# Feed-forward first projection (ff1) on the tensor engine issued as two 256-token matmul streams per PSUM bank

A Trainium2 kernel in raw Bass, reviewed for correctness before it was run.

## The reference

~~~python
import jax, jax.numpy as jnp
from jax import lax
import numpy as np
D_MODEL = 1024
BATCH = 1
SEQ = 512
DEPTH = 2
A_WIDTH = 512
A_GROUPS = 8
A_CHUNK = 128
B_HEADS = 8
B_NOPE = 64
B_ROPE = 32
B_VDIM = 64
B_QK = B_NOPE + B_ROPE
B_Q_LORA = 384
B_KV_LORA = 256
Q_BLOCK = 128
ROPE_BASE = 10000.0
C_HEADS = 8
C_DK = 64
C_DV = 64
C_CONV = 4
C_CHUNK = 64
C_QKV = C_HEADS * (2 * C_DK + C_DV)
C_Z = C_HEADS * C_DV
N_BRANCH = 3
BRANCH_WIDTH = 512
D_FF = 4 * D_MODEL
EPS = 1e-6
SPLIT_SIZES = (A_WIDTH, A_WIDTH, B_Q_LORA, B_KV_LORA, B_ROPE, C_QKV, C_Z, C_HEADS, C_HEADS, N_BRANCH * D_MODEL)
D_IN = 2 * A_WIDTH + B_Q_LORA + B_KV_LORA + B_ROPE + C_QKV + C_Z + 2 * C_HEADS + N_BRANCH * D_MODEL
kernel_name = "hybrid_gated_gmlp_mla_deltanet"
def rms_norm(x, g):
    xf = x.astype(jnp.float32)
    y = xf * lax.rsqrt(jnp.mean(xf * xf, axis=-1, keepdims=True) + EPS)
    return (y * g.astype(jnp.float32)).astype(x.dtype)
def l2_normalize(x):
    xf = x.astype(jnp.float32)
    return xf * lax.rsqrt(jnp.sum(xf * xf, axis=-1, keepdims=True) + EPS)
def rope_tables(positions):
    half = B_ROPE // 2
    inv_freq = 1.0 / (ROPE_BASE ** (jnp.arange(half, dtype=jnp.float32) / half))
    ang = positions.astype(jnp.float32)[..., None] * inv_freq
    return jnp.cos(ang)[:, :, None, :], jnp.sin(ang)[:, :, None, :]
def rope_tail(x, cos, sin):
    half = B_ROPE // 2
    x_pass = x[..., :B_NOPE]
    x1 = x[..., B_NOPE:B_NOPE + half].astype(jnp.float32)
    x2 = x[..., B_NOPE + half:].astype(jnp.float32)
    rot = jnp.concatenate([x1 * cos - x2 * sin, x1 * sin + x2 * cos], axis=-1)
    return jnp.concatenate([x_pass, rot.astype(x.dtype)], axis=-1)
def spatial_gating_branch(a_u, a_v, sgu_norm_g, w_s, b_s):
    b, s, _ = a_u.shape
    n = s // A_CHUNK
    u = jax.nn.gelu(a_u, approximate=False)
    v = rms_norm(jax.nn.gelu(a_v, approximate=False), sgu_norm_g)
    vg = v.reshape(b, n, A_CHUNK, A_GROUPS, A_WIDTH // A_GROUPS)
    tril = jnp.tril(jnp.ones((A_CHUNK, A_CHUNK), dtype=bool))
    w = jnp.where(tril[None], w_s, jnp.zeros_like(w_s))
    sv = jnp.einsum('gts,bnsgc->bntgc', w, vg) + b_s.T[:, :, None]
    return u * sv.reshape(b, s, A_WIDTH)
def causal_block_attention(q, k, v):
    b, s, h, dq = q.shape
    nb = s // Q_BLOCK
    qb = q.reshape(b, nb, Q_BLOCK, h, dq).transpose(1, 0, 2, 3, 4)
    key_pos = jnp.arange(s)
    scale = dq ** -0.5
    def one_block(args):
        q_blk, i = args
        q_pos = i * Q_BLOCK + jnp.arange(Q_BLOCK)
        sc = jnp.einsum('bqhd,bkhd->bhqk', q_blk, k, preferred_element_type=jnp.float32) * scale
        sc = jnp.where(key_pos[None, :] <= q_pos[:, None], sc, -jnp.inf)
        p = jax.nn.softmax(sc, axis=-1)
        return jnp.einsum('bhqk,bkhv->bqhv', p.astype(v.dtype), v)
    out = lax.map(one_block, (qb, jnp.arange(nb)))
    return out.transpose(1, 0, 2, 3, 4).reshape(b, s, h, v.shape[-1])
def mla_branch(q_lat, kv_lat, k_rope, cos, sin, q_lat_norm_g, w_q_up, kv_lat_norm_g, w_kv_up, q_norm_g, k_norm_g):
    b, s, _ = q_lat.shape
    q = (rms_norm(q_lat, q_lat_norm_g) @ w_q_up).reshape(b, s, B_HEADS, B_QK)
    kv = (rms_norm(kv_lat, kv_lat_norm_g) @ w_kv_up).reshape(b, s, B_HEADS, B_NOPE + B_VDIM)
    k_nope, v = kv[..., :B_NOPE], kv[..., B_NOPE:]
    k = jnp.concatenate([k_nope, jnp.broadcast_to(k_rope[:, :, None, :], (b, s, B_HEADS, B_ROPE))], axis=-1)
    q = rope_tail(rms_norm(q, q_norm_g), cos, sin)
    k = rope_tail(rms_norm(k, k_norm_g), cos, sin)
    o = causal_block_attention(q, k, v)
    return o.reshape(b, s, B_HEADS * B_VDIM)
def causal_depthwise_conv(x, w):
    c = x.shape[-1]
    return lax.conv_general_dilated(x, w[:, None, :].astype(x.dtype), window_strides=(1,),
                                    padding=[(C_CONV - 1, 0)], dimension_numbers=('NWC', 'WIO', 'NWC'),
                                    feature_group_count=c)
def chunked_gated_delta_rule(q, k, v, g, beta):
    b, s, h, dk = q.shape
    dv = v.shape[-1]
    n = s // C_CHUNK
    q = q * (dk ** -0.5)
    def chunk(x):
        return x.reshape(b, n, C_CHUNK, h, -1).transpose(0, 3, 1, 2, 4)
    qc, kc, vc = chunk(q), chunk(k), chunk(v)
    gc = jnp.cumsum(g.reshape(b, n, C_CHUNK, h).transpose(0, 3, 1, 2), axis=-1)
    bc = beta.reshape(b, n, C_CHUNK, h).transpose(0, 3, 1, 2)
    tril = jnp.tril(jnp.ones((C_CHUNK, C_CHUNK), dtype=bool))
    strict = jnp.tril(jnp.ones((C_CHUNK, C_CHUNK), dtype=bool), -1)
    diff = gc[..., :, None] - gc[..., None, :]
    decay = jnp.exp(jnp.where(tril, diff, -jnp.inf))
    k_beta = kc * bc[..., None]
    v_beta = vc * bc[..., None]
    lower = jnp.where(strict, jnp.einsum('bhncd,bhnsd->bhncs', k_beta, kc) * decay, 0.0)
    a_mat = lower + jnp.eye(C_CHUNK, dtype=lower.dtype)
    rhs = jnp.concatenate([v_beta, k_beta * jnp.exp(gc)[..., None]], axis=-1)
    sol = lax.linalg.triangular_solve(a_mat, rhs, left_side=True, lower=True, unit_diagonal=True)
    u, w = sol[..., :dv], sol[..., dv:]
    intra = jnp.where(tril, jnp.einsum('bhncd,bhnsd->bhncs', qc, kc) * decay, 0.0)
    xs = tuple(jnp.moveaxis(t, 2, 0) for t in (qc, kc, u, w, intra, gc))
    def step(state, inp):
        q_i, k_i, u_i, w_i, a_i, g_i = inp
        v_new = u_i - jnp.einsum('bhck,bhkv->bhcv', w_i, state)
        o = (jnp.einsum('bhck,bhkv->bhcv', q_i * jnp.exp(g_i)[..., None], state)
             + jnp.einsum('bhcs,bhsv->bhcv', a_i, v_new))
        g_last = g_i[..., -1]
        state = (state * jnp.exp(g_last)[..., None, None]
                 + jnp.einsum('bhck,bhcv->bhkv', k_i * jnp.exp(g_last[..., None] - g_i)[..., None], v_new))
        return state, o
    state0 = jnp.zeros((b, h, dk, dv), dtype=jnp.float32)
    _, o = lax.scan(step, state0, xs)
    return o.transpose(1, 0, 3, 2, 4).reshape(b, s, h, dv)
def gated_deltanet_branch(c_qkv, c_z, c_b, c_a, conv_w, a_log, dt_bias, o_norm_g):
    b, s, _ = c_qkv.shape
    qkv = jax.nn.silu(causal_depthwise_conv(c_qkv, conv_w))
    q, k, v = jnp.split(qkv, [C_HEADS * C_DK, 2 * C_HEADS * C_DK], axis=-1)
    q = l2_normalize(q.reshape(b, s, C_HEADS, C_DK))
    k = l2_normalize(k.reshape(b, s, C_HEADS, C_DK))
    v = v.reshape(b, s, C_HEADS, C_DV).astype(jnp.float32)
    beta = jax.nn.sigmoid(c_b.astype(jnp.float32))
    g = -jnp.exp(a_log.astype(jnp.float32)) * jax.nn.softplus(c_a.astype(jnp.float32) + dt_bias.astype(jnp.float32))
    o = chunked_gated_delta_rule(q, k, v, g, beta)
    o = rms_norm(o, o_norm_g) * jax.nn.silu(c_z.reshape(b, s, C_HEADS, C_DV).astype(jnp.float32))
    return o.reshape(b, s, C_HEADS * C_DV).astype(c_qkv.dtype)
def setup_inputs(seed: int = 0) -> dict:
    key = jax.random.key(seed)
    ks = jax.random.split(key, 24)
    f32 = jnp.float32
    def nrm(k, shape, scale):
        return jax.random.normal(k, shape, f32) * scale
    def gain(k, shape):
        return 1.0 + 0.02 * jax.random.normal(k, shape, f32)
    x = jax.random.normal(ks[0], (BATCH, SEQ, D_MODEL), f32)
    offset = jax.random.randint(ks[1], (BATCH, 1), 0, 4096, dtype=jnp.int32)
    positions = offset + jnp.arange(SEQ, dtype=jnp.int32)[None, :]
    dt = jnp.exp(jax.random.uniform(ks[15], (DEPTH, C_HEADS), f32) * (jnp.log(0.1) - jnp.log(0.001)) + jnp.log(0.001))
    return {
        "x": x,
        "positions": positions,
        "norm1_g": gain(ks[2], (DEPTH, D_MODEL)),
        "w_in": nrm(ks[3], (DEPTH, D_MODEL, D_IN), D_MODEL ** -0.5),
        "sgu_norm_g": gain(ks[4], (DEPTH, A_WIDTH)),
        "w_spatial": nrm(ks[5], (DEPTH, A_GROUPS, A_CHUNK, A_CHUNK), A_CHUNK ** -0.5),
        "b_spatial": gain(ks[6], (DEPTH, A_GROUPS, A_CHUNK)),
        "q_lat_norm_g": gain(ks[7], (DEPTH, B_Q_LORA)),
        "w_q_up": nrm(ks[8], (DEPTH, B_Q_LORA, B_HEADS * B_QK), B_Q_LORA ** -0.5),
        "kv_lat_norm_g": gain(ks[9], (DEPTH, B_KV_LORA)),
        "w_kv_up": nrm(ks[10], (DEPTH, B_KV_LORA, B_HEADS * (B_NOPE + B_VDIM)), B_KV_LORA ** -0.5),
        "q_norm_g": gain(ks[11], (DEPTH, B_QK)),
        "k_norm_g": gain(ks[12], (DEPTH, B_QK)),
        "conv_w": nrm(ks[13], (DEPTH, C_CONV, C_QKV), C_CONV ** -0.5),
        "a_log": jnp.log(jax.random.uniform(ks[14], (DEPTH, C_HEADS), f32, 1.0, 16.0)),
        "dt_bias": dt + jnp.log(-jnp.expm1(-dt)),
        "o_norm_g": gain(ks[16], (DEPTH, C_DV)),
        "w_branch": nrm(ks[17], (DEPTH, N_BRANCH, BRANCH_WIDTH, D_MODEL), BRANCH_WIDTH ** -0.5),
        "w_out": nrm(ks[18], (DEPTH, D_MODEL, D_MODEL), D_MODEL ** -0.5),
        "norm2_g": gain(ks[19], (DEPTH, D_MODEL)),
        "w_ff1": nrm(ks[20], (DEPTH, D_MODEL, D_FF), D_MODEL ** -0.5),
        "w_ff2": nrm(ks[21], (DEPTH, D_FF, D_MODEL), D_FF ** -0.5),
    }
def reference(x, positions, norm1_g, w_in, sgu_norm_g, w_spatial, b_spatial, q_lat_norm_g, w_q_up,
              kv_lat_norm_g, w_kv_up, q_norm_g, k_norm_g, conv_w, a_log, dt_bias, o_norm_g,
              w_branch, w_out, norm2_g, w_ff1, w_ff2):
    b, s, d = x.shape
    cos, sin = rope_tables(positions)
    split_points = [int(c) for c in np.cumsum(SPLIT_SIZES)[:-1]]
    for l in range(DEPTH):
        h = rms_norm(x, norm1_g[l])
        proj = h @ w_in[l]
        a_u, a_v, q_lat, kv_lat, k_rope, c_qkv, c_z, c_b, c_a, gates = jnp.split(proj, split_points, axis=-1)
        y_a = spatial_gating_branch(a_u, a_v, sgu_norm_g[l], w_spatial[l], b_spatial[l])
        y_b = mla_branch(q_lat, kv_lat, k_rope, cos, sin, q_lat_norm_g[l], w_q_up[l],
                         kv_lat_norm_g[l], w_kv_up[l], q_norm_g[l], k_norm_g[l])
        y_c = gated_deltanet_branch(c_qkv, c_z, c_b, c_a, conv_w[l], a_log[l], dt_bias[l], o_norm_g[l])
        branches = jnp.stack([y_a, y_b, y_c], axis=2)
        y = jnp.einsum('bsnc,ncd->bsnd', branches, w_branch[l])
        gate = jax.nn.sigmoid(gates.reshape(b, s, N_BRANCH, d))
        merged = jnp.einsum('bsnd,bsnd->bsd', gate, y)
        x = x + merged @ w_out[l]
        h2 = rms_norm(x, norm2_g[l])
        x = x + jnp.square(jax.nn.relu(h2 @ w_ff1[l])) @ w_ff2[l]
    return x
_drawn_inputs = setup_inputs
def setup_inputs(seed=0):
    import zlib
    import numpy as np
    out = dict(_drawn_inputs(seed))
    spreads = {}
    factors = {'norm1_g': 2.69,
     'sgu_norm_g': 8.0,
     'b_spatial': 6.48,
     'q_lat_norm_g': 8.0,
     'kv_lat_norm_g': 8.0,
     'q_norm_g': 8.0,
     'k_norm_g': 8.0,
     'o_norm_g': 6.561}
    for name, (base, spread) in spreads.items():
        noise = np.random.default_rng([zlib.crc32(name.encode()), seed]).standard_normal(out[name].shape)
        drawn = base * np.exp(spread * noise) if base else spread * noise
        out[name] = __import__('jax').numpy.asarray(drawn.astype(out[name].dtype))
    for name, factor in factors.items():
        out[name] = (out[name] * factor).astype(out[name].dtype)
    return out
~~~

## The kernel before

This version passed the check below.

Parts that the change does not touch are left out, as marked.

~~~python
from contextlib import ExitStack
import numpy as np
import concourse.bass as bass
from concourse import mybir
F32 = mybir.dt.float32
F32R = mybir.dt.float32r
I32 = mybir.dt.int32
ALU = mybir.AluOpType
ACT = mybir.ActivationFunctionType
AX = mybir.AxisListType
P = 128
DEPTH = 2
SEQ = 512
D = 1024
TT = SEQ // P
KD = D // P
A_WIDTH, A_GROUPS = 512, 8
HEADS = 8
PAIRS = HEADS // 2
NOPE, ROPE, VDIM = 64, 32, 64
QK = NOPE + ROPE
Q_LORA, KV_LORA = 384, 256
CHUNK, CDIM = 64, 64
CHUNKS = SEQ // CHUNK
CONV = 4
FF = 4 * D
EPS = 1e-6
ROPE_BASE = 10000.0
NEG = -1.0e30
A_U, A_V = 0, 512
Q_LAT = 1024
KV_LAT = Q_LAT + Q_LORA
K_ROPE = KV_LAT + KV_LORA
C_Q = K_ROPE + ROPE
C_K, C_V = C_Q + 512, C_Q + 1024
C_Z = C_Q + 1536
C_B = C_Z + 512
C_A = C_B + HEADS
GATES = C_A + HEADS
D_IN = GATES + 3 * D
MISC_A, MISC_B, MISC_ROPE = 0, 32, 64
def chains(step):
    return [(par, step - par) for par in range(2) if 0 <= step - par < CHUNKS]
TILES = (
# ... lines 45 to 51 left out
TILE_NO = {t: n for n, t in enumerate(TILES)}
# ... lines 53 to 66 left out
UNITS = unit_order()
UNIT_NO = {u: n for n, u in enumerate(UNITS)}
U = len(UNITS)
UCOLS = 1024
RAW, RING = 2, 4
FF0 = UNIT_NO[("ff1", 0)]
GROUPS, TURN = 8, 11
LEAD = FF0 + 4
SPLITS = LEAD + (GROUPS - 1) * TURN + 7
FF_LOADS = LEAD + 4 * (GROUPS - 1)
PLACES = ("p1", "f0", "p2", "f1", "p5", "p6", "f2", "p7", "p3", "f3", "p4")
LATE_PLACES = ("p1", "f0", "p2", "f1", "p5", "p6", "f2", "f3", "p7", "p3", "p4")
LAST_PLACES = ("p1", "p2", "p5", "p6", "p7", "p4", "p3")
# ... lines 80 to 88 left out
CST = {}
# ... lines 90 to 94 left out
NCST = _at
NCST_F32 = CST["pair"][0]
LOW, STACK = 32, 32 + HEADS
FRONT, BACK = 1664, 348
PRM = {}
# ... lines 100 to 104 left out
NPRM = _at
ROUND = 1.5 * 2.0 ** 23
TWO_PI = (6.28125, 8117 * 2.0 ** -22, 2 * np.pi - 6.28125 - 8117 * 2.0 ** -22)
ROPE_STEPS = 16
# ... lines 109 to 140 left out
def hybrid_trunk(nc, stream, params, x, positions, constants, out):
    with ExitStack() as ctx:
        def sb(name, shape, dt=F32):
            return ctx.enter_context(nc.sbuf_tensor(name, shape, dt))
        def sem(name):
            return ctx.enter_context(nc.semaphore(name))
        krope, trig = sb("krope", [P, TT, ROPE]), sb("trig", [P, 2, TT, ROPE // 2])
        sb("front", [P, (FRONT - 1536) // 4])
        hHi, hLo = sb("hHi", [P, KD, SEQ], F32R), sb("hLo", [P, KD, SEQ], F32R)
        wraw = sb("wraw", [P, RAW, UCOLS])
        wHi, wLo = sb("wHi", [P, RING, UCOLS], F32R), sb("wLo", [P, RING, UCOLS], F32R)
        cst, prm = sb("cst", [P, NCST_F32]), sb("prm", [P, NPRM])
        bsp2, lowrow = sb("bsp2", [2 * HEADS, P]), sb("lowrow", [2 * HEADS, 1])
# ... lines 154 to 167 left out
        def at(kib, name, shape, dt=F32):
            with ExitStack() as below:
                if kib:
                    below.enter_context(nc.sbuf_tensor(f"below_{name}", [P, kib * 256], F32))
                return below.enter_context(nc.sbuf_tensor(name, shape, dt))
# ... lines 173 to 218 left out
        ps = ctx.enter_context(nc.psum_tensor("ps", [P, 8, 512], F32))
# ... lines 220 to 298 left out
        Y = 6
        HEAD_BANKS = (0, 0, 2, 0, 4, 2, 4, 6)
# ... lines 301 to 308 left out
        def halves(half):
            return np.s_[half * 512:(half + 1) * 512]
        def tile_home(n):
            return ps[:, 4 + n] if n in (2, 3) else bank_of(n)
        RECTIFIED, MIXED, LOW_DONE, LOW_MIXED = 1, 2, 3, 4
        def vector_count(layer, n, step):
            return layer * per.vector_tile + n // 4 * 14 + (0, 3, 6, 10)[n % 4] + step
        SQUARED, HIGH_DONE, HIGH_MIXED = 1, 2, 3
# ... lines 317 to 321 left out
        ADDED = ("p1", "p2", "p5", "p6", "p7", "p3", "p4")
# ... lines 323 to 328 left out
        def _(sp):
# ... lines 330 to 388 left out
            final = DEPTH - 1
            def store(t, tokens, half):
                cols = np.s_[half * 512:(half + 1) * 512]
                sp.dma_start(out[t * P:(t + tokens) * P, cols].rearrange("(t p) d -> p t d", p=P), y[:, t:t + tokens, cols]).then_inc(out_stored, 16)
            last = GROUPS - 1
            sp.wait_ge(corner_added, added_count(final, last, "p2"))
# ... lines 395 to 399 left out
            for i in range(2):
                sp.wait_ge(corner_added, added_count(final, last, "p3", i))
                store(i, 1, 1)
        @block.gpsimd
        def _(pool):
            def high(slot, loads):
                pool.wait_ge(raw_loaded[slot % RAW], 16 * loads)
                pool.sem_inc(split_begun, 1)
                nc.gpsimd.tensor_scalar(wHi[:, slot], wraw[:, slot % RAW], 1.0, 0.0, ALU.mult, ALU.add).then_inc(unit_high, 1)
            def low(slot, done_before):
                pool.wait_ge(unit_high, done_before + 1)
                nc.gpsimd.tensor_tensor(wLo[:, slot], wraw[:, slot % RAW], wHi[:, slot].bitcast(F32),
                                        ALU.subtract).then_inc(unit_split, 1)
            def split(slot, loads, done_before):
                high(slot, loads)
                low(slot, done_before)
            for slot in range(RAW):
                high(slot, 1)
            for slot in range(RAW):
                low(slot, slot)
            for slot in range(RAW, RING):
                split(slot, slot // RAW + 1, slot)
            def split_front(layer):
                with pool.Fori(0 if layer else 1, LEAD // RING) as turn:
                    n = turn * RING
                    for slot in range(RING):
                        pool.wait_ge(unit_done, layer * per.unit_done + n + slot - RING + 1)
                        split(slot, turn * (RING // RAW) + (layer * FF_LOADS // RAW + slot // RAW + 1), layer * LEAD + n + slot)
            def low_part(layer, group, place, source):
                at = split_no(group, place)
                pool.wait_ge(high_copied, layer * per.high_copied + at - LEAD + 1)
                nc.gpsimd.tensor_tensor(wLo[:, at % RING], source, wHi[:, at % RING].bitcast(F32), ALU.subtract).then_inc(unit_split, 1)
            def sum_upper(layer, group):
                pool.wait_ge(first_in, layer * per.corner_in + 16 * group + 16)
                pool.dma_start(b1112[:], stream[layer * U + corner_unit(group, 0, 1)], accum_op=ALU.add).then_inc(sum_b, 16)
            def sum_lower(layer, group):
                pool.wait_ge(w12_in, layer * per.corner_in + 16 * group + 16)
                pool.dma_start(w12[:], stream[layer * U + corner_unit(group, 1, 1)], accum_op=ALU.add).then_inc(sums_done, 16)
            def sum_left(layer, group):
                pool.wait_ge(sums_done, sums_count(layer, group, T3))
                pool.wait_ge(unit_split, layer * per.unit_split + split_no(group, "p1") + 1)
                pool.dma_start(w11[:], w12[:], accum_op=ALU.add).then_inc(sums_done, 16)
            def sum_corners(layer, group):
                pool.wait_ge(sums_done, sums_count(layer, group, T2))
                pool.wait_ge(unit_split, layer * per.unit_split + split_no(group, "p2") + 1)
                pool.dma_start(w21[:], w11[:], accum_op=ALU.add).then_inc(sums_done, 16)
            for layer in range(DEPTH):
                split_front(layer)
                sum_upper(layer, 0)
                sum_lower(layer, 0)
                for group in range(GROUPS - 1):
                    low_part(layer, group, "p1", w11[:])
                    low_part(layer, group, "f0", ff1_raw(0))
                    sum_left(layer, group)
                    low_part(layer, group, "p2", w21[:])
                    low_part(layer, group, "f1", ff1_raw(1))
                    sum_corners(layer, group)
                    low_part(layer, group, "p5", b1112[:])
                    low_part(layer, group, "p6", w11[:])
                    low_part(layer, group, "f2", ff1_raw(0))
                    if group == GROUPS - 2:
                        low_part(layer, group, "f3", ff1_raw(1))
                    low_part(layer, group, "p7", w12[:])
                    low_part(layer, group, "p3", w22[:])
                    sum_upper(layer, group + 1)
                    if group < GROUPS - 2:
                        low_part(layer, group, "f3", ff1_raw(1))
                    sum_lower(layer, group + 1)
                    low_part(layer, group, "p4", w21[:])
                low_part(layer, GROUPS - 1, "p1", w11[:])
                sum_left(layer, GROUPS - 1)
                low_part(layer, GROUPS - 1, "p2", w21[:])
                low_part(layer, GROUPS - 1, "p5", b1112[:])
                sum_corners(layer, GROUPS - 1)
                low_part(layer, GROUPS - 1, "p6", w11[:])
                low_part(layer, GROUPS - 1, "p7", w12[:])
                low_part(layer, GROUPS - 1, "p4", w21[:])
                low_part(layer, GROUPS - 1, "p3", w22[:])
        @block.tensor
        def _(pe):
            pe.wait_ge(ident_in, 16)
            for layer in range(DEPTH):
                mm = nc.tensor.matmul
                def S(n):
                    return ps[:, 2 + n]
                def passes(o, l, lc, r, rc, start, stop):
                    (lh, ll), (rh, rl) = l, r
                    mm(o, lh[lc], rh[rc], start=start, stop=False)
                    mm(o, lh[lc], rl[rc], start=False, stop=False)
                    return mm(o, ll[lc], rh[rc], start=False, stop=stop)
                def turn_stream(norm, columns):
                    source = y if norm else xin
                    for d in columns:
                        if norm == 0 and d % 2 == 0:
                            pe.wait_ge(x_in[d // 2], 16)
                        if norm % 2 and d % 4 == 0:
                            pe.wait_ge(x_added, layer * per.x_added + d + 4)
                        if norm == 2 and d % 4 == 0:
                            pe.wait_ge(corner_added, added_count(layer, GROUPS - 1, "p3" if d else "p4"))
                        if norm % 2 and d in (2, 3):
                            pe.wait_ge(h_lo, 8 * norm + d - 1)
                        if norm % 2 == 0 and d >= 6:
                            pe.wait_ge(h_lo, 8 * norm + d - 5)
                        for t in range(TT):
                            last = nc.tensor.transpose(stream_bank(norm, d)[:, t * P:(t + 1) * P], source[:, t, d * P:(d + 1) * P], ident)
                        last.then_inc(x_turned, 1)
                def sum_stream(norm):
                    pe.wait_ge(rows_squared, 8 * norm + 8)
                    pe.wait_ge(h_lo, 8 * norm + 3)
                    for t in range(TT):
                        for half in range(2):
                            last = mm(S(2)[:, t * P:(t + 1) * P], rowsq[:, half, t:t + 1].broadcast_to([P, P]), ident, start=half == 0, stop=half == 1,
                                      is_transpose=True)
                    last.then_inc(stat_summed, 1)
                def wide_sums(half, kk):
                    unit = UNIT_NO[("out", 4 * half + kk)]
                    slot = unit % RING
                    pe.wait_ge(unit_split, layer * per.unit_split + unit + 1)
                    for t in range(TT):
                        d = 4 * half + t
                        if kk == 0 and d >= 6:
                            pe.wait_ge(x_added, layer * per.x_added + d - 5)
                        for i in range(2):
                            k = 2 * kk + i
                            last = passes(sums_bank(d), (mHi, mLo), np.s_[:, k, t * P:(t + 1) * P], (wHi, wLo), np.s_[:, slot, i * 512:(i + 1) * 512], k == 0, k == 7)
                        if kk == 3 and t < 3:
                            last.then_inc(sums_full, 1)
                    last.then_inc(unit_done, 1)
                def project(tile, steps=range(KD)):
                    n, u = TILE_NO[tile], UNIT_NO[tile]
                    if steps[0] == 0:
                        if layer == 0 and n in (5, 6):
                            pe.wait_ge(bank_read[n % 2], 1)
                        elif n >= 7 or layer and n >= 2:
                            pe.wait_ge(bank_read[n % 2], layer * per.bank_read + n // 2)
                        pe.wait_ge(unit_split, layer * per.unit_split + u + 1)
                    slot = u % RING
                    for k in steps:
                        if n == 0:
                            pe.wait_ge(h_lo, layer * per.h_lo + k + 1)
                        last = passes(tile_bank(layer, n), (wHi, wLo), np.s_[:, slot, k * P:(k + 1) * P], (hHi, hLo), np.s_[:, k], k == 0, k == KD - 1)
                    if steps[-1] == KD - 1:
                        last.then_inc(unit_done, 1)
                def high_step(slot, k):
                    pe.wait_ge(unit_high, slot + 1)
                    pe.wait_ge(h_lo, k + 1)
                    mm(bank_of(slot), wHi[:, slot, k * P:(k + 1) * P], hHi[:, k], start=k == 0, stop=False)
                    mm(bank_of(slot), wHi[:, slot, k * P:(k + 1) * P], hLo[:, k], start=False, stop=False)
                def low_step(slot, k):
                    pe.wait_ge(unit_split, slot + 1)
                    last = mm(bank_of(slot), wLo[:, slot, k * P:(k + 1) * P], hHi[:, k], start=False, stop=k == KD - 1)
                    if k == KD - 1:
                        last.then_inc(unit_done, 1)
                def sum_squares(kind):
                    pe.wait_ge(csq_ready, layer * per.csq_ready + 4 * kind + 4)
                    if kind:
                        pe.wait_ge(ksum_copied, layer * per.ksum_copied + 1)
                    for j in range(4):
                        last = mm(S(0)[32 * j:32 * j + 32], c("ind"), csq[:, j], start=True, stop=True)
                    last.then_inc(csq_summed, 1)
                def turn_sums(kind):
                    pe.wait_ge(ksum_copied, layer * per.ksum_copied + kind + 1)
                    for t in range(TT):
                        last = nc.tensor.transpose(S(3 + kind)[:, t * P:(t + 1) * P], (ksum, qsum)[kind][:, t * P:(t + 1) * P], ident)
                    last.then_inc(ksum_turned, 1)
                def turn_decay():
                    pe.wait_ge(decay_rows, layer * per.decay_rows + 1)
                    for t in range(TT):
                        last = nc.tensor.transpose(S(1)[:, t * STACK:(t + 1) * STACK], xrow[0:STACK, t * P:(t + 1) * P],
                                                   c("ident", parts=STACK)[:, 0:STACK])
                    last.then_inc(g_turned, 1)
                def cumulate():
                    pe.wait_ge(g_token, layer * per.g_token + 1)
                    pe.wait_ge(tri_done, 1)
                    mm(S(2)[:, 0:32], tri[:], gtok[:, :, 0:HEADS], start=True, stop=True)
# ... lines 575 to 666 left out
                def recur(step):
# ... lines 668 to 700 left out
                    for j in range(PAIRS):
                        for par, m in both:
                            if m:
                                last = mm(S(step % 2)[hs(m), j * 64:j * 64 + 64], kqe[cs(par), j, m // 2, m % 2, 1], state[cs(par), j],
                                          start=j == 0, stop=False, skip_group_check=True)
                    if step:
                        last.then_inc(query_done, 1)
# ... lines 708 to 722 left out
                def chunk_output(step):
                    for j in range(PAIRS):
                        for par, m in chains(step):
                            hs = np.s_[64 * (m % 2):64 * (m % 2) + 64]
                            last = mm(S(step % 2)[hs, j * 64:j * 64 + 64], gated[hs, m // 2, 1, 2 * j + par], vnew[hs, step % 2, j],
                                      start=m == 0 and j == 0, stop=j == PAIRS - 1, skip_group_check=True)
                    last.then_inc(o_done, 1)
                def turn_delta_output(tt):
# ... lines 731 to 736 left out
                def branch_out(br, first, beside=None):
                    for d2 in range(4):
# ... lines 739 to 756 left out
                        for i in range(2):
# ... lines 758 to 760 left out
                            for k in range(4):
                                last = passes(S(4 + i), (wHi, wLo), np.s_[:, slot, k * 256 + i * P:k * 256 + (i + 1) * P],
                                              (bHi, bLo), np.s_[:, k], k == 0, k == 3)
                        last.then_inc(unit_done, 1)
# ... lines 765 to 848 left out
                for n in range(2):
# ... lines 850 to 852 left out
                    for t in range(TT):
# ... lines 854 to 856 left out
                        for k in range(2):
                            last = passes(S(g % 4), (latHi, latLo), np.s_[:, 3 + k, t * P:(t + 1) * P],
                                          (wHi, wLo), np.s_[:, slot, k * 512:(k + 1) * 512], k == 0, k == 1)
                        if t == TT - 1:
                            last.then_inc(unit_done, 1)
                        else:
                            last.then_inc(up_done, 1)
                def project_q(n, after, early):
# ... lines 865 to 867 left out
                    for t in range(TT):
                        g = 8 + n * TT + t
                        pe.wait_ge(up_copied, layer * per.up_copied + g - 3)
                        for k in range(3):
                            last = passes(S(g % 4)[:, 0:384].rearrange("p (a n) -> p a n", a=2), (latHi, latLo), np.s_[:, k, t * P:(t + 1) * P],
                                          (wHi, wLo), np.s_[:, slot:slot + 2, k * 192:(k + 1) * 192], k == 0, k == 2)
                        if t == TT - 1:
                            last.then_inc(unit_done, 2)
# ... lines 876 to 920 left out
                    last.then_inc(pT_done, 1)
                def weigh_quad(quad):
                    i = quad // 2
                    pe.wait_ge(pT_copied, layer * per.pT_copied + 4 * quad + 4)
                    if quad % 2 == 0 and i >= 2:
                        pe.wait_ge(b_lo, layer * per.b_lo + 2 + i - 1)
                    for j in range(quad % 2 * 2, quad % 2 * 2 + 2):
                        for kb in range(i + 1):
                            for par in range(2):
                                h = 2 * j + par
                                last = mm(S(4 + i % 2)[64 * par:64 * par + 64, j * P:(j + 1) * P], vtm[:, kb, h * 64:h * 64 + 64],
                                          turned_probs(8 * i + h)[:, kb * P:(kb + 1) * P], start=kb == 0, stop=kb == i, skip_group_check=True)
                    last.then_inc(pv_done, 1)
                for n in range(32 + 3):
                    if n < 32:
                        scores(n)
                        project(("au", n // 8), range(n % 8, n % 8 + 1))
                    else:
                        project(("gate1", 0), range(2 * (n - 32), 2 * (n - 31)))
                    if 2 <= n <= 33:
                        turn_probs(n - 2)
                    if n % 4 == 2 and n >= 6:
                        weigh_quad((n - 6) // 4)
                def sum_av():
                    pe.wait_ge(asq_added, layer * per.asq_added + 3)
                    mm(S(0), c("ones"), asq[:], start=True, stop=True).then_inc(asq_step, 1)
                    pe.wait_ge(wsp_masked, layer * per.wsp_masked + 1)
                    for g in range(8):
                        last = nc.tensor.transpose(S(1 + g // 4)[:, g % 4 * P:(g % 4 + 1) * P], p("wsp")[:, g * P:(g + 1) * P], ident)
                        if g % 4 == 3:
                            last.then_inc(wsp_turned, 1)
                def turn_av(t):
                    if t == 0:
                        pe.wait_ge(av_scaled, layer * per.av_scaled + 4)
                        pe.wait_ge(wsp_copied, layer * per.wsp_copied + 2)
                        pe.wait_ge(ainv_ready, layer * per.ainv_ready + 1)
                    if t >= 2:
                        pe.wait_ge(vtok_ready, layer * per.vtok_ready + t - 1)
                    for j in range(4):
                        last = nc.tensor.transpose(S(t % 2)[:, j * P:(j + 1) * P], avT[:, j, t * P:(t + 1) * P], ident)
                    last.then_inc(av_turned, 1)
                def mix_tokens(pair):
                    pe.wait_ge(vtok_ready, layer * per.vtok_ready + 4)
                    for j in pair:
                        if j >= 2:
                            pe.wait_ge(bval_ready, layer * per.bval_ready + j - 1)
                        mm(S(2 + j % 2), pairr[:, 0, j], biasr[:].unsqueeze(1).broadcast_to([P, TT, P]), start=True, stop=False,
                           skip_group_check=True)
                    for j in pair:
                        for t in range(TT):
                            for par in range(2):
                                g = 2 * j + par
                                last = mm(S(2 + j % 2)[64 * par:64 * par + 64, t * P:(t + 1) * P], vtok[:, t, g * 64:g * 64 + 64], wspT[:, g],
                                          start=False, stop=t == 3, skip_group_check=True)
                        last.then_inc(sv_done, 1)
                def beside(d2):
                    pair = (2 * d2 % 4, 2 * d2 % 4 + 1)
                    if d2 < 2:
                        for t in pair:
                            turn_av(t)
                    else:
                        mix_tokens(pair)
                branch_out(1, 1, beside)
                branch_out(0, 2)
                for half in range(2):
                    for kk in range(4):
                        pe.wait_ge(m_lo, layer * per.m_lo + 2 * kk + 2)
                        if half and kk == 0:
                            pe.wait_ge(y_read, layer * per.y_read + 24)
                        wide_sums(half, kk)
                        if half and kk < 2:
                            turn_stream(2 * layer + 1, range(2 * kk, 2 * kk + 2))
                def ff1(n, steps=range(KD)):
                    at = ff1_no(n)
                    slot = at % RING
                    if steps[0] == 0:
                        if n < 2:
                            pe.wait_ge(bank_read[n], (layer + 1) * per.bank_read)
                        elif n >= 4:
                            before = n - 4 if n < 6 else n - 2
                            pe.wait_ge(vector_tile, vector_count(layer, before, LOW_DONE if before % 4 < 2 else LOW_MIXED))
                        pe.wait_ge(unit_split, layer * per.unit_split + at + 1)
                    for k in steps:
                        if n == 0:
                            pe.wait_ge(h_lo, layer * per.h_lo + 8 + k + 1)
                        last = passes(tile_home(n), (wHi, wLo), np.s_[:, slot, k * P:(k + 1) * P], (hHi, hLo), np.s_[:, k], k == 0, k == KD - 1)
                    if steps[-1] == KD - 1:
                        last.then_inc(unit_done, 1)
                def corner(group, place, kind, bank, opens, after=None):
                    at = split_no(group, place)
                    slot, b = at % RING, group % 2
                    pe.wait_ge(unit_split, layer * per.unit_split + at + 1)
                    if after and after[0] < GROUPS - 1:
                        pe.wait_ge(corner_added, added_count(layer, *after))
                    for i in range(2):
                        if after and after[0] == GROUPS - 1:
                            pe.wait_ge(corner_added, added_count(layer, *after, i))
                        for k in range(2):
                            tokens, cols = np.s_[:, kind, k, i * P:(i + 1) * P], np.s_[:, slot, k * 512:(k + 1) * 512]
                            mm(ps[:, bank + i], fHi[b][tokens], wHi[cols], start=opens and k == 0, stop=False, skip_group_check=True)
                            mm(ps[:, bank + i], fHi[b][tokens], wLo[cols], start=False, stop=False, skip_group_check=True)
                            last = mm(ps[:, bank + i], fLo[b][tokens], wHi[cols], start=False, stop=k == 1, skip_group_check=True)
                        if i == 0:
                            last.then_inc(first_done, 1)
                    last.then_inc(unit_done, 1)
                ff1(0, range(0, 4))
                turn_stream(2 * layer + 1, range(4, KD))
                sum_stream(2 * layer + 1)
                ff1(1, range(0, 4))
                ff1(0, range(4, KD))
                ff1(1, range(4, KD))
                ff1(2)
                ff1(3)
                pe.wait_ge(rl_done, 2 * layer + 2)
                for g in range(GROUPS - 1):
                    X = chain_bank(g)
                    pe.wait_ge(vector_tile, vector_count(layer, 4 * g + 1, LOW_DONE))
                    corner(g, "p1", 0, X, True, (g - 2, "p4") if g >= 2 else None)
                    ff1(4 * g + 4)
                    pe.wait_ge(vector_tile, vector_count(layer, 4 * g + 3, LOW_DONE))
                    corner(g, "p2", 2, Y, True, (g - 1, "p3") if g else None)
                    ff1(4 * g + 5)
                    pe.wait_ge(vector_tile, vector_count(layer, 4 * g + 3, LOW_MIXED))
                    corner(g, "p5", 4, Y, True, (g, "p2"))
                    corner(g, "p6", 5, X, False, (g, "p1"))
                    ff1(4 * g + 6)
                    if g == GROUPS - 2:
                        ff1(4 * g + 7)
                    corner(g, "p7", 1, X, False, (g, "p6"))
                    corner(g, "p3", 6, Y, False, (g, "p5"))
                    if g < GROUPS - 2:
                        ff1(4 * g + 7)
                    corner(g, "p4", 3, X, False, (g, "p7"))
                g = GROUPS - 1
                X, X2 = chain_bank(g), chain_bank(g - 1)
                pe.wait_ge(vector_tile, vector_count(layer, 4 * g + 1, LOW_DONE))
                corner(g, "p1", 0, X, True, (g - 2, "p4"))
                pe.wait_ge(vector_tile, vector_count(layer, 4 * g + 3, LOW_DONE))
                corner(g, "p2", 2, X2, True, (g - 1, "p4"))
                pe.wait_ge(vector_tile, vector_count(layer, 4 * g + 3, LOW_MIXED))
                corner(g, "p5", 4, Y, True, (g - 1, "p3"))
                corner(g, "p6", 5, X, False, (g, "p1"))
                corner(g, "p7", 1, X, False, (g, "p6"))
                corner(g, "p4", 3, X, False, (g, "p7"))
                corner(g, "p3", 6, Y, False, (g, "p5"))
                if layer < DEPTH - 1:
                    turn_stream(2 * layer + 2, range(KD))
        @block.scalar
        def _(act):
            act.dma_start(cst[:, 0:P], constants[:, 0:P]).then_inc(ident_in, 16)
            act.dma_start(prm[:, 0:PRM["bsp"][0]], params[0][:, 0:PRM["bsp"][0]]).then_inc(prm_loaded, 16)
            nc.scalar.preload_act_table(ACT.Ln)
            def tokens(ap):
                return ap.rearrange("(t p) d -> p t d", p=P)
            def square_row(layer, norm, half, t):
                if norm == 0 and t == 0:
                    for part in range(2):
                        act.wait_ge(x_in[2 * half + part], 16)
                if norm % 2:
                    act.wait_ge(x_added, layer * per.x_added + 4 * half + t + 1)
                if norm == 2:
                    act.wait_ge(corner_added, added_count(layer, GROUPS - 1, "p3" if half else "p4"))
                if half or t >= 2:
                    act.wait_ge(rows_squared, 8 * norm + 4 * half + t - 1)
                source = y if norm else xin
                nc.scalar.activation(squares[:, t % 2], source[:, t, halves(half)], ACT.Square, accum_out=rowsq[:, half, t:t + 1]).then_inc(rows_squared, 1)
            def stream_high(layer, norm):
                gain = "g2" if norm % 2 else "g1"
                if norm % 2 == 0:
                    act.wait_ge(prm_loaded, 16 * (norm // 2 + 1))
                if norm == 2:
                    for t in range(TT):
                        square_row(layer, norm, 0, t)
                for d in range(KD):
                    act.wait_ge(x_turned, 8 * norm + d + 1)
                    nc.scalar.activation(hHi[:, d], stream_bank(norm, d), ACT.Copy, scale=p(gain, d)).then_inc(h_high, 1)
                    if norm == 0 and d >= 4:
                        square_row(layer, norm, 0, d - 4)
# ... lines 1099 to 1102 left out
                if norm == 2:
                    act.dma_start(tokens(out), y[:]).then_inc(y_stored, 16)
                if norm % 2 == 0:
                    for t in range(TT):
# ... lines 1107 to 1124 left out
            for layer in range(DEPTH):
# ... lines 1126 to 1385 left out
                act.wait_ge(score_done, layer * per.score_done + 32)
                act.dma_start(y[:], tokens(out if layer else x)).then_inc(x_loaded, 16)
                branch_gates(1, 1)
                act.wait_ge(unit_done, layer * per.unit_done + UNIT_NO[("y1", 3)] + 1)
# ... lines 1390 to 1400 left out
                def high_part(group, place, source, ready, count):
                    at = split_no(group, place)
                    act.wait_ge(ready, count)
                    act.wait_ge(unit_done, layer * per.unit_done + at - RING + 1)
                    nc.scalar.copy(wHi[:, at % RING], source).then_inc(high_copied, 1)
                def high_ff1(group, n):
                    tile = 4 * group + 4 + n
# ... lines 1408 to 1415 left out
                def square(n):
                    act.wait_ge(vector_tile, vector_count(layer, n, RECTIFIED))
                    ins = f(tile_home(n), relu[:, n % 2], ACT.Square)
                    if n % 4 < 2:
                        if n >= 4:
# ... lines 1421 to 1423 left out
                def high_tile(n):
                    k, b, halves = n % 2, n // 4 % 2, tile_home(n).rearrange("p (h t) -> p h t", h=2)
                    act.wait_ge(vector_tile, vector_count(layer, n, MIXED))
                    if n % 4 < 2:
                        nc.scalar.copy(cross[:, k], tile_home(n)[:, 256:])
                        nc.scalar.copy(fHi[b][:, 0:2, k], halves).then_inc(scalar_tile, 1)
                    else:
# ... lines 1431 to 1480 left out
        def _(dve):
# ... lines 1482 to 1495 left out
            def stream_low(norm, columns=range(KD)):
# ... lines 1497 to 1499 left out
                for d in columns:
                    dve.wait_ge(h_high, 8 * norm + d + 1)
                    nc.vector.scalar_tensor_tensor(hLo[:, d], stream_bank(norm, d), p(gain, d), hHi[:, d].bitcast(F32), ALU.mult, ALU.subtract).then_inc(h_lo, 1)
            def add_stream(half, full, done):
                for t in range(TT):
# ... lines 1505 to 1543 left out
            for layer in range(DEPTH):
# ... lines 1545 to 1943 left out
                def rectify(n):
# ... lines 1945 to 1947 left out
                    if n >= 2:
                        dve.wait_ge(scalar_tile, scalar_count(layer, n - 2, SQUARED))
                    stt(relu[:, n % 2], tile_home(n), 0.0, rstdT[:], ALU.max, ALU.mult).then_inc(vector_tile, 1)
                def mix_halves(n):
                    k, bank = n % 2, tile_home(n)
                    dve.wait_ge(scalar_tile, scalar_count(layer, n, SQUARED))
                    if n % 4 < 2:
# ... lines 1955 to 1963 left out
                def low_tile(n):
                    k, b, halves = n % 2, n // 4 % 2, tile_home(n).rearrange("p (h t) -> p h t", h=2)
                    kinds = np.s_[:, 0:2, k] if n % 4 < 2 else np.s_[:, 2:4, k]
                    dve.wait_ge(scalar_tile, scalar_count(layer, n, HIGH_DONE))
# ... lines 1968 to 2118 left out
def kernel(x, positions, norm1_g, w_in, sgu_norm_g, w_spatial, b_spatial, q_lat_norm_g, w_q_up,
# ... lines 2120 to 2131 left out
    }
    nc = bacc.Bacc("TRN2", target_bir_lowering=False, num_devices=1)
    args = [nc.dram_tensor(n, v.shape, mybir.dt.from_np(v.dtype), kind="ExternalInput").ap() for n, v in arrays.items()]
    out = nc.dram_tensor("out", (SEQ, D), F32, kind="ExternalOutput").ap()
# ... lines 2136 to 2139 left out
~~~

## The change

The ff1 projection computes each 128-row tile of hidden units over all 512 tokens with three fp32r passes per contraction step. The change issues each step as two matmul triples, one for tokens 0–255 and one for tokens 256–511, matching the two halves that the later Strassen-like mixing reads. `passes` gains a `skip` argument, so that two accumulations may be open in one bank. Semaphores, ring slots and the weight stream stay as they were.

~~~diff
--- before.py
+++ after.py
@@ -481,13 +481,13 @@
             for layer in range(DEPTH):
                 mm = nc.tensor.matmul
                 def S(n):
                     return ps[:, 2 + n]
-                def passes(o, l, lc, r, rc, start, stop):
+                def passes(o, l, lc, r, rc, start, stop, skip=False):
                     (lh, ll), (rh, rl) = l, r
-                    mm(o, lh[lc], rh[rc], start=start, stop=False)
-                    mm(o, lh[lc], rl[rc], start=False, stop=False)
-                    return mm(o, ll[lc], rh[rc], start=False, stop=stop)
+                    mm(o, lh[lc], rh[rc], start=start, stop=False, skip_group_check=skip)
+                    mm(o, lh[lc], rl[rc], start=False, stop=False, skip_group_check=skip)
+                    return mm(o, ll[lc], rh[rc], start=False, stop=stop, skip_group_check=skip)
                 def turn_stream(norm, columns):
                     source = y if norm else xin
                     for d in columns:
                         if norm == 0 and d % 2 == 0:
@@ -1002,9 +1002,11 @@
                         pe.wait_ge(unit_split, layer * per.unit_split + at + 1)
                     for k in steps:
                         if n == 0:
                             pe.wait_ge(h_lo, layer * per.h_lo + 8 + k + 1)
-                        last = passes(tile_home(n), (wHi, wLo), np.s_[:, slot, k * P:(k + 1) * P], (hHi, hLo), np.s_[:, k], k == 0, k == KD - 1)
+                        for tokens in (np.s_[0:256], np.s_[256:512]):
+                            last = passes(tile_home(n)[:, tokens], (wHi, wLo), np.s_[:, slot, k * P:(k + 1) * P], (hHi, hLo), np.s_[:, k, tokens],
+                                          k == 0, k == KD - 1, skip=True)
                     if steps[-1] == KD - 1:
                         last.then_inc(unit_done, 1)
                 def corner(group, place, kind, bank, opens, after=None):
                     at = split_no(group, place)
~~~

## The check

The check is the build for the chip, then a run in the instruction-level simulator with its race detector on. The run must end, and the outputs must be finite and agree with the reference within bounds. The ways it can end:

A. it passes
B. a data race: two accesses to the same memory (SBUF, PSUM or DRAM) that nothing orders, a PSUM bank conflict among them
C. a semaphore race: a wait that different increments can meet, or an increment or clear that is not ordered with a wait and can change what the wait sees
D. deadlock or hang: instructions wait on each other for ever, whether the build finds the cycle, the simulator stops, or the run times out
E. NaN or inf turns up in an output or on the way
F. wrong values: finite, but they differ from the reference by more than the check allows
G. a read of memory that was never written or still holds another tile's data, or an access out of bounds
H. the build refuses the kernel: no space, an operand or instruction that the hardware rules do not allow, or a check of the builder such as low-precision accumulation
I. the chip stops the program with an error

## The review, before the run

**PSUM accumulation (highest risk).** `tile_home(n)` is one whole bank: 512 fp32, or 2 KiB per partition. The new loop writes columns 0:256 and 256:512 of it alternately. Both halves pass `k == 0` as `start`, and the k loop is outside the token loop. The PSUM page of the Trainium skill says that a starting matmul clears the written-bits of the whole 2 KiB bank in every quadrant it writes, not only those of its own columns. The tile uses all four quadrants.

Trace for any n:
- k=0, half 0: the hi·hi matmul starts, clears all bits and writes columns 0:256. The hi·lo and lo·hi matmuls accumulate. The left half holds the complete k=0 term.
- k=0, half 1: the hi·hi matmul starts and clears the bits of all 512 columns, the left half's included. Columns 256:512 are written and accumulated, and their bits are set.
- k=1, half 0: hi·hi has `start=False`, but the bits of columns 0:256 are clear, so it overwrites. The k=0 sum is lost. The next two passes accumulate.
- k=1..7, half 1: accumulates properly.

Columns 256:512 therefore hold eight contraction steps, and columns 0:256 hold k=1..7 only. This happens for all 32 ff1 tiles in both layers. `skip=True` removes the check on open groups and does not change the bits.

The kernel's other code shows that the simulator models a bank-wide clear. `recur` opens with `start=j == 0` and relies on that one start to clear the columns of j=1..3. `chunk_output` uses `start=m == 0 and j == 0` in the same way. `weigh_quad` restarts per j, but it finishes each column block before the next start. The new loop does not. Running all k for one half before the other, or starting only on the first half, would be sound.

**Size of the error.** 128 of 1024 contraction terms are missing for tokens 0–255. That is about 1/8 of the preactivation variance, or about 35% rms error before the squared ReLU. With ff2 at unit scale this gives about 0.5 absolute in the residual. Layer 2 then applies attention whose q and k gains are near 8, so its logits are sharp and amplify the difference. A kernel that spends three fp32r passes per product is held to far less error than this. Every value stays finite, because the left half is overwritten with valid products.

**Semaphores.** `last` is the lo·hi matmul of the second half at k=7, and `last.then_inc(unit_done, 1)` still fires once per unit. Matmuls complete in order, so that increment also covers the first half. The waits on `unit_split`, `bank_read`, `vector_tile` and `h_lo` sit before the token loop, with unchanged counts. Safe.

**Split tiles.** `ff1(0, range(0, 4))` and `ff1(1, range(0, 4))` resume later with k=4..7 and `start=False`. They use different banks, and the order between them is unchanged. Safe apart from the fault above.

**Ring slots and operands.** The weight slice `np.s_[:, slot, k * P:(k + 1) * P]` is read twice before `unit_done`, so the slot is held long enough. `hHi` and `hLo` are only read. Safe.

**Shapes and build.** `tile_home(n)[:, tokens]` is [128, 256], and `np.s_[:, k, tokens]` gives a [128, 256] moving operand. The two ranges tile 0:512 without overlap. `tokens` is local to `ff1`. No dtype changes, and `skip` defaults to False for other callers. Safe.

**Races and bank conflicts.** PE is still the only writer until `unit_done`, and the scalar and vector engines gate as before. Safe.

**Uninitialised reads.** Every column is written at k=0 and again later. Safe.

Least trusted: `k == 0, k == KD - 1, skip=True` inside the `for tokens` loop.

Chances: A 4%, B 1%, C 0.5%, D 0.5%, E 1%, F 90%, G 1%, H 2%, I 0%.

Forecast: F

## The result

The version gave wrong values.

~~~text
output 0 (1, 512, 1024): relative error 7.638e-02 (under 2e-2 is asked for); farthest at (0, 103, 223): 9.205963134765625 for 21.991790771484375
~~~

## Why

**The fault.** The two halves of one PSUM bank are accumulated in turn, and both halves open with a clearing start:

`for tokens in (np.s_[0:256], np.s_[256:512]):`
`k == 0, k == KD - 1, skip=True)`

`tile_home(n)` is one bank of 512 fp32 columns. The Trainium skill's page on PSUM says that a starting matmul clears the written-bits of the whole 2 KiB bank in every quadrant it writes. It clears bits only and leaves the data.

**Order of events for one tile:**
1. k=0, columns 0:256: the first pass starts the bank, and the next two passes add. The k=0 term is complete.
2. k=0, columns 256:512: the first pass has `start=True` again. It clears the bits of all 512 columns, including the left half just written.
3. k=1, columns 0:256: the first pass has `start=False`, but the bits are clear, so it overwrites. The k=0 term is gone, and the two later passes add.
4. For k=2 to 7 both halves add normally.

Tokens 256–511 receive all eight steps. Tokens 0–255 receive k=1 to 7 and lack 128 of the 1024 contraction terms. The loop does this for every ff1 tile in both layers. For tiles 0 and 1 the loss happens inside the first call, `range(0, 4)`.

**The message.** Each surviving value is an ordinary finite product, so the output stays finite. The farthest element is at token 103, inside the damaged half: 9.206 against 21.992, a difference of about 12.79. The relative error is 7.638e-02, against the 2e-2 asked for.

**What has nothing to do with it.** The `skip` argument in `passes` does not alter the arithmetic. It passes on `skip_group_check`, which lets two groups stay open in one bank. Whether the build would refuse the code without it is not run. The semaphore waits, `last.then_inc(unit_done, 1)` and the ring slots are unchanged, and the token slices of the two halves together cover the earlier range.

**Repair.** No repaired version is shown. The smallest one that the evidence supports keeps the loop and starts only on the first half:

`k == 0 and tokens.start == 0` in place of `k == 0` (not run).

The single start clears all 512 columns. The right half's first pass then finds clear bits and overwrites, and every later pass adds. By the rule above this would cure the values and not merely silence the check. `skip=True` stays. Going back to one 512-column `passes` call per step is the earlier version, which passed.

Exchanging the loops inside `ff1` is not enough for tiles 0 and 1. Their k range is split over two calls, so the right half's start in the first call would clear the left half's bits. k=4 in the second call would then overwrite k=0 to 3 (not run).

**Not settled.** No intermediate tile is printed, so the loss is derived from the code and not observed. How much of the 12.79 arises in each layer is unknown. How far layer 2's mixing carries the error to later tokens is unknown as well.

## On a chip

Yes: the same clear happens on a trn2 chip, so tokens 0–255 would lose their first contraction step with no error raised. This rests on the Trainium skill's PSUM page, which reports it as measured that a second start in the same bank and quadrant makes the first group's next matmul overwrite its partial sum. This kernel was not run on a chip.

## The review in hindsight

The review named the cause and the letter. The deciding step was the trace by k and half, above all "hi·hi has `start=False`, but the bits of columns 0:256 are clear, so it overwrites." It also used `recur` and `chunk_output`, in a version that had passed, as evidence that one start clears columns beyond its own.

There is one real flaw, in its suggested repair: "Running all k for one half before the other, or starting only on the first half, would be sound." The second option holds. The first fails for tiles 0 and 1 if it is done inside `ff1`, because `ff1(0, range(0, 4))` and `ff1(0, range(4, KD))` split the contraction. The right half would start while the left half still had k=4 to 7 to add. The review had listed these split calls as safe apart from the fault, but did not test the repair against them.

Its figure of about 0.5 absolute is a typical size by estimate. The printed worst element is off by about 12.79, and nothing shown separates the part added by layer 2.

## What to carry to other kernels

When one matmul output is divided into column pieces within a PSUM bank, list the starts in issue order and ask which unfinished sums share that bank and those quadrants. A start clears the bits of the whole bank there, so a start issued while another piece there holds a partial sum makes that piece's next matmul overwrite the sum. A flag that skips the group check does not change this. Test a proposed loop order against every caller, including calls that split the contraction.
